# A change to a kernel

A Trainium2 kernel in raw Bass. Each change is traced through the code before it is run; then its result is given, and at the end why.

## The inputs

From the reference program:

~~~python
D_MODEL = 1024
BATCH = 1
SEQ = 512
DEPTH = 2
GRID_W = 64
CTX_LEN = 256
HEAD_DIM = 64
D_MIX = D_MODEL
A_HEADS = D_MIX // (2 * HEAD_DIM)
A_DIM = A_HEADS * HEAD_DIM
B_Q_HEADS = D_MIX // (2 * HEAD_DIM)
B_KV_HEADS = max(1, B_Q_HEADS // 4)
B_Q_DIM = B_Q_HEADS * HEAD_DIM
B_KV_DIM = B_KV_HEADS * HEAD_DIM
C_HEADS = D_MIX // HEAD_DIM
C_DIM = C_HEADS * HEAD_DIM
EVEN_SPLITS = (3 * A_DIM, A_DIM, A_HEADS, A_HEADS, A_HEADS, A_HEADS, B_Q_DIM, B_KV_DIM, B_KV_DIM)
IN_EVEN = sum(EVEN_SPLITS)
IN_ODD = 3 * C_DIM
SHORT_CONV = 3
DELTA_CHUNK = 64
Q_BLOCK = 128
NA_ROWS_MAX = 8
NA_COLS = 16
ROPE_THETA = 10000.0
N_EXPERTS = 16
EXPERT_FF = D_MODEL
EC_CAPACITY = 2
N_EVEN = (DEPTH + 1) // 2
N_ODD = DEPTH // 2
EPS = 1e-6
F32 = jnp.float32
kernel_name = 'hybrid_deltanet_gqa_natten_ecmoe_dit'
~~~

The reference program's inputs, by name, type and shape:

~~~text
x: float32 [1, 512, 1024]
c: float32 [1, 1024]
ctx: float32 [1, 256, 1024]
c_ctx: float32 [1024]
ada_w: float32 [2, 1024, 6144]
ada_b: float32 [2, 6144]
ln1_g: float32 [2, 1024]
ln2_g: float32 [2, 1024]
even_w_in: float32 [1, 1024, 2848]
even_conv_w: float32 [1, 3, 1536]
even_a_log: float32 [1, 2, 8]
even_dt_bias: float32 [1, 2, 8]
even_out_norm_g: float32 [1, 64]
even_q_norm_g: float32 [1, 64]
even_k_norm_g: float32 [1, 64]
even_w_out: float32 [1, 1024, 1024]
odd_w_in: float32 [1, 1024, 3072]
odd_rpb: float32 [1, 16, 15, 31]
odd_w_out: float32 [1, 1024, 1024]
router_w: float32 [2, 1024, 16]
expert_w_gate: float32 [2, 16, 1024, 1024]
expert_w_up: float32 [2, 16, 1024, 1024]
expert_w_down: float32 [2, 16, 1024, 1024]
final_norm_g: float32 [1024]
~~~

## The kernel

This version passes the check below. Parts that the changes do not touch are left out, as marked.

~~~python
from contextlib import ExitStack
import numpy as np
import concourse.bass as bass
from concourse import mybir
from concourse.alu_op_type import AluOpType as ALU
ACT = mybir.ActivationFunctionType
AX = mybir.AxisListType.X
F32 = mybir.dt.float32
P = 128
D = 1024
KT = D // P
CTX, LAT = 256, 512
TOK = CTX + LAT
# ... lines 14 to 16 left out
AH = 8
# ... lines 18 to 21 left out
RING = 8
# ... lines 23 to 30 left out
MODROWS = ((0, 1), (4, 3), (2, 5))
# ... lines 32 to 51 left out
def bias_windows(rpb):
    q, wi = np.meshgrid(np.arange(128), np.arange(256), indexing="ij")
    out = []
    for j in (0, 1, 3):
        qc, qr = 16 * j + q // 8, q % 8
        kc, kr = 16 * j - 8 + wi // 8, wi % 8
        first = np.clip(qc - 8, 0, 48)
        near = (kc >= first) & (kc < first + 16)
# ... lines 60 to 64 left out
def lay_out(a):
# ... lines 66 to 73 left out
    for l in range(2):
        for r in range(3):
            for q in range(4):
                first = MODROWS[r][q // 2] * 1024 + q % 2 * 512
                adab[l, 32 * q:32 * q + 2, r] = a["ada_b"][l, first:first + 512]
# ... lines 79 to 112 left out
def build(nc, t, out):
    ctx = ExitStack()
    with ctx:
# ... lines 116 to 142 left out
        def region(first, words, pattern=None, **kw):
            assert first + words <= WORK, (first, words, WORK)
            ap = work[:, first:first + words]
            return ap.rearrange(pattern, **kw) if pattern else ap
        gb_rows = nc.dram_tensor("gb_rows", [32, TOK], F32, kind="Internal").ap()
# ... lines 148 to 151 left out
        mask_rows = nc.dram_tensor("mask_rows", [2 * NT, P, AH * P], F32, kind="Internal").ap()
        beta_rows = nc.dram_tensor("beta_rows", [2 * NT, P, AH * P], F32, kind="Internal").ap()
# ... lines 154 to 156 left out
        def add(kind, *args):
            stream.append((kind, args))
# ... lines 159 to 209 left out
        def ada_gates_pe(pe, l):
# ... lines 211 to 215 left out
            for g, (w, v) in enumerate(gates_of(l)):
# ... lines 217 to 223 left out
        def ada_finish_act(act, l):
            for g, (w, v) in enumerate(gates_of(l)):
# ... lines 226 to 276 left out
        def norm_act(act, n, tiles, junk, ctx_too, w, A, ready, by_tile=False):
# ... lines 278 to 280 left out
            for i, tt in enumerate(tiles):
# ... lines 282 to 576 left out
        def gqa_pe(pe):
# ... lines 578 to 581 left out
            def scores(n):
# ... lines 583 to 591 left out
                for e, bank, first, width in parts:
# ... lines 593 to 595 left out
                    mm = pe.matmul(ps[:, bank, col:col + width], QT[half(e), c, tt * P:(tt + 1) * P],
                                   KTB[half(e), first:first + width], start=True, stop=True)
# ... lines 598 to 696 left out
                    ada_rows_dve(dve, l, r, 7)
                if n == 5:
                    ada_finish_dve(dve, 0, (1,))
                turned(n)
                if n % 4 == 0 and n >= 4:
                    heads_out(n // 4 - 1)
            ada_rows_dve(dve, 1, 2, 7)
            heads_out(NT - 1)
        def gqa_act(act):
            def exponentials(n):
                if n >= 2:
                    act.wait_ge(gq_tr, exps(n - 1))
                i, at = 2 * (n % 2), 2 * n
                if short(n):
                    for e in range(2):
                        act.wait_ge(gq_max, at + e + 1)
                        nc.scalar.activation(PB[:, n % 2, e, 0:CTX], ps[:, 2 * e, 0:CTX], ACT.Exp, bias=NEGM[:, i + e:i + e + 1],
                                             accum_out=RSUM[:, at + e:at + e + 1]).then_inc(gq_exp, 1)
                    return
                act.wait_ge(gq_max, at + 1)
                nc.scalar.activation(PB[:, n % 2, 0, 0:512], ps[:, 0, :], ACT.Exp, bias=NEGM[:, i:i + 1],
                                     accum_out=RSUM[:, at:at + 1]).then_inc(gq_exp, 1)
                act.wait_ge(gq_max, at + 2)
                nc.scalar.activation(PB[:, n % 2, 1, :], SCORES[:, TOK:2 * TOK], ACT.Exp, bias=NEGM[:, i + 1:i + 2],
                                     accum_out=RSUM[:, at + 1:at + 2]).then_inc(gq_exp, 1)
                nc.scalar.activation(PB[:, n % 2, 0, 512:TOK], ps[:, 1, 0:256], ACT.Exp, bias=NEGM[:, i:i + 1],
                                     accum_out=RINV[:, at:at + 1]).then_inc(gq_exp, 1)
            def turned(n):
                act.wait_ge(gq_tr, exps(n, 2))
                if n >= 2:
                    act.wait_ge(gq_pv, n - 1)
                width = CTX if short(n) else 512
                nc.scalar.copy(PT[:, n % 2, 1, 0:width], ps[:, 4, 0:width]).then_inc(gq_pta, 1)
            def inverses(tt):
                act.wait_ge(hd_r, tt + 1)
                if tt >= 2:
                    act.wait_ge(gq_o, tt - 1)
                nc.scalar.copy(RBG[:, tt % 2, :], ps[:, 5, :]).then_inc(hd_rb, 1)
            exponentials(0)
            for n in range(PAIRS):
                if n + 1 < PAIRS:
                    exponentials(n + 1)
                turned(n)
                if n % 4 == 3:
                    inverses(n // 4)
        XS = region(16200, 2 * XW, "p (b n) -> p b n", b=2)
        CV = region(16200 + 2 * XW, 2 * XW, "p (b n) -> p b n", b=2)
        CC = region(7168, 3 * TOK, "p (b n) -> p b n", b=3)
        QKVT = region(20900, NT * 3 * 512, "p (t n) -> p t n", t=NT)
        cv_zero, cv_x, cv_c, cv_s, cv_tr, cv_outd, cv_outa = (sem(n) for n in (
            "cv_zero", "cv_x", "cv_c", "cv_s", "cv_tr", "cv_outd", "cv_outa"))
# ... lines 748 to 762 stand in the diff
            return max(batch[-1] + 1 for batch in DECAYS if n in batch)
        def first_decay(n):
            return min(batch[0] for batch in DECAYS if n in batch)
        def conv_pe(pe):
            def back(c):
                pe.wait_ge(cv_s, c + 1)
                if c < 2:
                    pe.wait_ge(gate_ok, c + 3)
                if c >= 2:
                    pe.wait_ge(cv_outd, c - 1)
                    pe.wait_ge(cv_outa, c - 1)
                b = 4 + 2 * (c % 2)
                for tt in range(NT):
                    bank, col = (b, (tt - CT) * P) if tt >= CT else (b + 1, tt * P)
                    tr = pe.transpose(ps[:, bank, col:col + P], CC[:, c % 3, tt * P:(tt + 1) * P], IDENT)
                tr.then_inc(cv_tr, 1)
            for c in range(CONV_TILES):
                if c >= 2:
                    pe.wait_ge(cv_x, c - 1)
                w = landed(pe, U_CONV + c).rearrange("p (k n) -> p k n", k=KT)
                b = 2 * (c % 2)
                if c < 2:
                    pe.wait_ge(gate_ok, c + 1)
                for k in range(KT):
                    pe.matmul(ps[:, b + 1, 0:CTX], w[:, k, :], A[:, k, 0:CTX], start=(k == 0), stop=(k == KT - 1))
                    mm = pe.matmul(ps[:, b, :], w[:, k, :], A[:, k, LO:LO + LAT], start=(k == 0), stop=(k == KT - 1))
                mm.then_inc(w_free, 1)
                if c >= 2:
                    back(c - 2)
            back(CONV_TILES - 2)
            back(CONV_TILES - 1)
        def conv_act(act):
            act.wait_ge(gq_pv, PAIRS)
            act.wait_ge(gq_o, NT)
            act.wait_ge(g_rows, 16)
            act.wait_ge(cv_zero, 1)
            for c in range(CONV_TILES + 3):
                if c < CONV_TILES:
                    act.wait_ge(w_free, U_CONV + c + 1)
                    if c >= 2:
                        act.wait_ge(cv_c, c - 1)
                    nc.scalar.copy(XS[:, c % 2, 1:1 + CTX], ps[:, 2 * (c % 2) + 1, 0:CTX])
                    nc.scalar.copy(XS[:, c % 2, 2 + CTX:2 + TOK], ps[:, 2 * (c % 2), :]).then_inc(cv_x, 1)
                if 1 <= c <= CONV_TILES:
                    m = c - 1
                    act.wait_ge(cv_c, m + 1)
                    if m >= 3:
                        act.wait_ge(cv_tr, m - 2)
                    nc.scalar.activation(CC[:, m % 3, 0:CTX], CV[:, m % 2, 0:CTX], ACT.Silu)
                    nc.scalar.activation(CC[:, m % 3, CTX:TOK], CV[:, m % 2, CTX + 1:TOK + 1], ACT.Silu).then_inc(cv_s, 1)
                    if c == CONV_TILES - 1:
                        dnorm_roots_act(act)
                if c >= 3:
                    m = c - 3
# ... lines 817 to 828 stand in the diff
            dve.wait_ge(g_rows, 16)
            for g in (0, 1 + CTX, XW - 1):
                last = nc.vector.memset(XS[:, :, g:g + 1], 0.0)
            last.then_inc(cv_zero, 1)
            for c in range(CONV_TILES + 2):
                if c < CONV_TILES:
                    dve.wait_ge(cv_x, c + 1)
                    if c >= 2:
                        dve.wait_ge(cv_s, c - 1)
                    y, x, n = CV[:, c % 2, 0:XW - 2], XS[:, c % 2, :], XW - 2
                    step(nc.vector.tensor_scalar(y, x[:, 0:n], CW[:, c, 0:1], None, ALU.mult))
                    step(nc.vector.scalar_tensor_tensor(y, x[:, 1:n + 1], CW[:, c, 1:2], y, ALU.mult, ALU.add))
                    nc.vector.scalar_tensor_tensor(y, x[:, 2:n + 2], CW[:, c, 2:3], y, ALU.mult, ALU.add).then_inc(cv_c, 1)
                if c >= 2:
                    m = c - 2
                    dve.wait_ge(cv_tr, m + 1)
                    nc.vector.tensor_copy(QKVT[:, CT:NT, m * P:(m + 1) * P],
                                          ps[:, 4 + 2 * (m % 2), :].rearrange("p (t n) -> p t n", n=P)).then_inc(cv_outd, 1)
                if c == CONV_TILES - 2:
                    dnorm_sums_dve(dve)
                elif c == CONV_TILES - 1:
                    dnorm_roots_dve(dve, step)
                    dnorm_scale_dve(dve, 0)
                elif c >= CONV_TILES:
                    dnorm_scale_dve(dve, c - CONV_TILES + 1)
        ORDER = [(0, 0), (1, 1), (1, 0), (0, 1), (2, 0), (5, 1), (3, 0), (4, 1), (4, 0), (3, 1), (5, 0), (2, 1)]
        RUNS = [(0, 4), (4, 6), (6, 12)]
        FIRST = 4
        def heads(first, n=P):
            return region(first, 8 * n, "p (h n) -> p h n", h=8)
        WX = ring_t[:, :].rearrange("p (s h n) -> p s h n", s=8, h=8)
        RMS = [region(0, 4096, "p (s h n) -> p s h n", s=4, h=8), WX[:, 4:8]]
        GT = region(19288, 1024, "p (t n) -> p t n", t=2)
        EBS = [heads(4096), heads(5120), heads(6144), heads(19288)]
        VLO = region(7168, 1024, "p (m n) -> p m n", m=32)
        NB = region(8192, 1024, "p (c r) -> p c r", c=32)
        T64S = [H[:, 0:2, 0:512].rearrange("p t (h n) -> p t h n", h=8)] + [
            region(first, 1024, "p (t h n) -> p t h n", t=2, h=8) for first in (4096, 8192)]
        WB = region(9216, 1024, "p (i c) -> p i c", i=32)
        VUP = region(10240, 1024, "p (m n) -> p m n", m=32)
        OUTER = region(11264, 256)
        KTR = region(16200, NT * 512, "p (t q n) -> p t q n", t=NT, q=4)
        S = region(30504, 1024, "p (d q n) -> p d q n", d=2, q=4)
        DO = heads(31528, HD)
        ATB = region(5120, 2048, "p (b h n) -> p b h n", b=2, h=8)
        RR, VN = heads(7168, HD), heads(7680, HD)
        KTL = region(10240, 1024, "p (b h n) -> p b h n", b=2, h=8)
        DSS = region(20312, 96 * 3, "p (w n) -> p w n", w=3)
        DSILU = region(20600, 1)
        def DJ(tt):
            return H[:, 2 + 2 * (tt % 2):4 + 2 * (tt % 2), 0:512]
        def RM(g):
# ... lines 881 to 888 left out
        row_land, tile_out = ([sem(f"{n}{b}") for b in range(4)] for n in ("row_land", "tile_out"))
        tile_in = [sem(f"tile_in{b}") for b in range(2)]
        (dn_e, dn_rb, dn_t, dn_kt, dn_qt, dn_rm, dn_eye, dn_v, dn_wd, dn_lp, dn_la, dn_ld, dn_cp, dn_cd, dn_ktl, dn_ok, dn_ra) = (
# ... lines 892 to 905 left out
        def cp(what, i):
            first = 5 * i if first_of(i) else 5 * i - 2
            return {"ks": first + 1, "qs": first + 2, "x": 5 * i + 3, "sm": 5 * i + (4 if last_of(i) else 6),
# ... lines 909 to 964 left out
        def prep_pe(pe, g):
# ... lines 966 to 969 left out
            elif g == 2:
                pe.wait_ge(dn_ok, FIRST)
            for t_, tt in enumerate(GROUPS[g]):
# ... lines 973 to 978 left out
            for t_, tt in enumerate(GROUPS[g]):
# ... lines 980 to 1066 left out
                mm = pe.matmul(ps[:, 2 + i % 2, q * P:(q + 1) * P], qtr(tt)[:, q, :], S[:, d, q, :], start=True, stop=True)
            mm.then_inc(dn_cp, 1)
        def chunks_pe(pe, lo, hi):
            g = RUNS.index((lo, hi))
            pe.wait_ge(dn_la, lv(VAB_, g, 1))
            if g == 2:
                pe.wait_ge(dn_ld, lv2(VAB_, 1))
            if g < 2:
                pe.wait_ge(dn_rm, 8 * (g + 2))
            chunk_first_pe(pe, lo)
            for i in range(lo, hi):
                tt, d = ORDER[i]
                pe.wait_ge(dn_cd, cd("rr", i))
                if i >= 1:
                    pe.wait_ge(dn_cd, cd("vn", i - 1))
                for h in range(8):
                    mm = pe.matmul(ps[:, 4, h * HD:(h + 1) * HD], WX[:, w_slot(tt, d), h, :], RR[:, h, :],
                                   start=True, stop=True)
                mm.then_inc(dn_cp, 1)
                if i + 1 < hi:
                    chunk_first_pe(pe, i + 1)
                pe.wait_ge(dn_cd, cd("vn", i))
                pe.wait_ge(dn_ktl, i + 1)
                if i >= 1:
                    pe.wait_ge(dn_cd, cd("s", i - 1))
                for q in range(4):
                    mm = pe.matmul(ps[:, 5, q * P:(q + 1) * P],
                                   KTL[:, i % 2, 2 * q:2 * q + 2, :].rearrange("p h n -> p (h n)"),
                                   VN[:, 2 * q:2 * q + 2, :].rearrange("p h n -> p (h n)"), start=True, stop=True)
                mm.then_inc(dn_cp, 1)
                pe.wait_ge(tile_in[i % 2], 16 * (i // 2 + 1))
                for h in range(8):
                    mm = pe.matmul(ps[:, 6 + i % 2, h * HD:(h + 1) * HD], attn(i, h), VN[:, h, :],
                                   start=True, stop=True)
                mm.then_inc(dn_cp, 1)
        def dn_pe(pe):
            prep_pe(pe, 0)
            prep_pe(pe, 1)
            levels_pe(pe, 0)
            chunks_pe(pe, *RUNS[0])
            prep_pe(pe, 2)
            levels_pe(pe, 1)
            chunks_pe(pe, *RUNS[1])
            levels_pe(pe, 2, lambda: [yt_pe(pe, n) for n in range(2)])
            chunks_pe(pe, *RUNS[2])
        def pack_act(act, g):
            for s in range(4):
                act.wait_ge(dn_rm, muls(g, s) - 4)
                for b in range(4):
                    r = slice(32 * b, 32 * b + 32)
                    last = nc.scalar.copy(packed(s)[r], RM(g)[r, s, :, 32 * b:32 * b + 32])
# ... lines 1118 to 1125 stand in the diff
            last.then_inc(dn_e, 1)
        def decay_exp_act(act, n):
            act.wait_ge(dn_e, first_decay(n) + n + 1)
            nc.scalar.activation(DECAY(n), DECAY(n), ACT.Exp, scale=-1.0).then_inc(dn_e, 1)
        def turned_act(act, n):
            g, t_ = n // 2, n % 2
            tt = GROUPS[g][t_]
            act.wait_ge(dn_t, 4 * g + t_ + 1)
            nc.scalar.copy(KTR[:, tt].rearrange("p q n -> p (q n)"), ps[:, gram_bank(t_, 0), :]).then_inc(dn_kt, 1)
            nc.scalar.copy(QKVT[:, tt, 0:512], ps[:, gram_bank(t_, 0) + 1, :]).then_inc(dn_qt, 1)
        def pair_psum(rows, bank, d):
            return ps[rows, bank, d * 256:d * 256 + 256].rearrange("p (h n) -> p h n", h=8)
        def diag(v, s):
            return v.rearrange("p (t d h) n -> p d t h n", t=2, d=2)[:, s]
        def levels_act(act, g):
            t64 = T64S[g]
            act.wait_ge(dn_v, 3 * g + 2)
            if g == 1:
                act.wait_ge(tile_out[0], spilled(0, 3))
            w = WX[:, w_slots(g):w_slots(g) + 4].rearrange("p (t d) h n -> p d t h n", d=2)
            for b in range(2):
                r = slice(32 * b, 32 * b + 32)
                nc.scalar.copy(t64[r, :, :, 32 * b:32 * b + 32], diag(VLO, 0)[r])
                r = slice(64 + 32 * b, 96 + 32 * b)
                nc.scalar.copy(t64[r, :, :, 32 * b:32 * b + 32], diag(VUP, 1)[r])
            if g < 2:
                act.wait_ge(tile_out[3], spilled(3, g + 2))
            for t_ in range(2):
                act.wait_ge(dn_lp, lp(GT_, g, t_))
                if g < 2:
                    nc.scalar.activation(GT[96:128, t_, :], ps[96:128, LBANK[t_][1], :], ACT.Copy, scale=-1.0)
                nc.scalar.activation(GT[32:64, t_, :], ps[32:64, LBANK[t_][0], :], ACT.Copy, scale=-1.0).then_inc(dn_la, 1)
            act.wait_ge(dn_zero, g // 2 + 1)
            for t_ in range(2):
                act.wait_ge(dn_lp, lp(V32_, g, t_))
                if g < 2:
                    nc.scalar.copy(w[64:96, 0, t_, :, 96:128], pair_psum(slice(64, 96), LBANK[t_][1], 0))
                    nc.scalar.copy(t64[64:96, t_, :, 32:64], pair_psum(slice(64, 96), LBANK[t_][1], 1))
                    nc.scalar.copy(w[96:128, 1, t_, :, 64:96], pair_psum(slice(96, 128), LBANK[t_][1], 1))
                nc.scalar.copy(w[0:32, 0, t_, :, 32:64], pair_psum(slice(0, 32), LBANK[t_][0], 0))
                nc.scalar.copy(t64[32:64, t_, :, 0:32], pair_psum(slice(32, 64), LBANK[t_][0], 0))
                nc.scalar.copy(w[32:64, 1, t_, :, 0:32], pair_psum(slice(32, 64), LBANK[t_][0], 1)).then_inc(dn_la, 1)
            for t_ in range(2):
                for d in range(2 if g < 2 else 1):
                    act.wait_ge(dn_lp, lp(G64_, g, t_, d))
                    last = nc.scalar.activation(g64(g, 2 * t_ + d)[64:128].rearrange("p h n -> p (h n)"),
                                                ps[64:128, LBANK[t_][d], :], ACT.Copy, scale=-1.0)
                last.then_inc(dn_la, 1)
            for t_ in range(2):
                act.wait_ge(dn_lp, lp(VAB_, g, t_, 0))
                last = nc.scalar.copy(w[0:64, 0, t_, :, 64:128], ps[0:64, LBANK[t_][0], :].rearrange("p (h n) -> p h n", h=8))
                if g < 2:
                    act.wait_ge(dn_lp, lp(VAB_, g, t_, 1))
                    last = nc.scalar.copy(w[64:128, 1, t_, :, 0:64],
                                          ps[64:128, LBANK[t_][1], :].rearrange("p (h n) -> p h n", h=8))
                last.then_inc(dn_la, 1)
        def dn_act(act):
            turned_act(act, 0)
            turned_act(act, 1)
            pack_act(act, 0)
            turned_act(act, 2)
            turned_act(act, 3)
            pack_act(act, 1)
            levels_act(act, 0)
            turned_act(act, 4)
            turned_act(act, 5)
            pack_act(act, 2)
            levels_act(act, 1)
            act.wait_ge(dn_v, 8)
            for n in range(2):
                gated_square(act, n)
            gated_roots(act, 0, 2)
            levels_act(act, 2)
        def prep_dve(dve, g, step):
            for s in range(4):
                n = 4 * g + s
# ... lines 1202 to 1208 stand in the diff
                n = 4 * g + s
                dve.wait_ge(row_land[n % 4], 16 * (g + 1))
                e = EB(n).rearrange("p (b e) n -> p b e n", e=2)
                nc.vector.tensor_tensor(e, gram_view(s // 2, 1), e, ALU.mult).then_inc(dn_rm, 1)
        class Inverse:
            def __init__(self, dve, g, step):
                self.g, self.step, self.done = g, step, 0
                dve.wait_ge(dn_ra, g + 1)
                dve.wait_ge(dn_eye, 2 * (g + 1))
                blocks = H[:, 4:6, 0:512].rearrange("p t (m c) -> p c t m", c=32)
                step(nc.vector.transpose(NB.rearrange("p c (t m) -> p c t m", t=2), blocks))
            def steps(self, count):
                for j in range(self.done, min(self.done + count, 31)):
                    k = 31 - j
                    o = OUTER[:, 0:k * (j + 1)].rearrange("p (i c) -> p i c", i=k)
                    self.step(nc.vector.tensor_tensor(o, bc(NB[:, j + 1:32, j:j + 1], [P, k, j + 1]),
                                                      bc(WB[:, j:j + 1, 0:j + 1], [P, k, j + 1]), ALU.mult))
                    self.step(nc.vector.tensor_tensor(WB[:, j + 1:32, 0:j + 1], WB[:, j + 1:32, 0:j + 1], o, ALU.subtract))
                    self.done = j + 1
            def end(self):
                self.steps(31)
                nc.vector.transpose(VLO.rearrange("p m c -> p c m"), WB.rearrange("p i c -> p c i")).then_inc(dn_v, 1)
                nc.vector.transpose(VUP.rearrange("p m i -> p i m"), WB).then_inc(dn_v, 1)
        def levels_zero_dve(dve, g):
            if g == 1:
                dve.wait_ge(tile_out[0], spilled(0, 3))
            nc.vector.memset(T64S[g][0:32, :, :, 32:64], 0.0)
            nc.vector.memset(T64S[g][96:128, :, :, 0:32], 0.0).then_inc(dn_v, 1)
        def levels_dve(dve, stage):
            g, t64 = 2, T64S[2]
            w = WX[:, w_slots(g):w_slots(g) + 4].rearrange("p (t d) h n -> p d t h n", d=2)
            if stage == V32_:
                dve.wait_ge(dn_zero, g // 2 + 1)
            for t_ in range(2):
                dve.wait_ge(dn_lp, lp(stage, g, t_))
                if stage == GT_:
                    nc.vector.tensor_scalar(GT[96:128, t_, :], ps[96:128, LBANK[t_][1], :], -1.0, None, ALU.mult) \
                        .then_inc(dn_ld, 1)
                elif stage == V32_:
                    nc.vector.tensor_copy(w[64:96, 0, t_, :, 96:128], pair_psum(slice(64, 96), LBANK[t_][1], 0))
                    nc.vector.tensor_copy(t64[64:96, t_, :, 32:64], pair_psum(slice(64, 96), LBANK[t_][1], 1))
                    nc.vector.tensor_copy(w[96:128, 1, t_, :, 64:96], pair_psum(slice(96, 128), LBANK[t_][1], 1)) \
                        .then_inc(dn_ld, 1)
                elif stage == G64_:
                    nc.vector.tensor_scalar(g64(g, 2 * t_ + 1)[64:128].rearrange("p h n -> p (h n)"),
                                            ps[64:128, LBANK[t_][1], :], -1.0, None, ALU.mult).then_inc(dn_ld, 1)
                else:
                    nc.vector.tensor_copy(w[64:128, 1, t_, :, 0:64],
                                          ps[64:128, LBANK[t_][1], :].rearrange("p (h n) -> p h n", h=8)).then_inc(dn_ld, 1)
        def col(v):
            return bc(v.unsqueeze(2), [P, 8, HD])
# ... lines 1260 to 1312 left out
        def dn_dve(dve, step):
# ... lines 1314 to 1335 left out
            def beside(i):
                if i < 8:
                    gated_gain(dve, step, i - 2)
                elif i == 9:
                    gated_sums(dve, 2)
                elif i == 10:
# ... lines 1342 to 1352 left out
        def eye_pool(pool, g):
# ... lines 1354 to 1358 left out
            first = flat[:, 0:32]
            nc.gpsimd.memset(bass.AP(first.tensor, first.offset, [first.ap[0], [33, 32]]), 1.0).then_inc(dn_eye, 1)
        def decay_pool(pool, n):
            tt, d = PREP[n]
            pool.wait_ge(dn_e, decays_to(n) + n + 1)
            if n >= 1:
                pool.wait_ge(tile_out[0], 16 * n)
            beta = GB[:, tt, d, 1, :].rearrange("p (t h) -> p t h", t=2)
            nc.gpsimd.tensor_tensor(BETA, DECAY(n), bc(beta.unsqueeze(3), [P, 2, 4, P]), ALU.mult).then_inc(dn_rb, 1)
            mask = AMASK[:, d, :].unsqueeze(1).unsqueeze(1)
            nc.gpsimd.tensor_tensor(DECAY(n), DECAY(n), bc(mask, [P, 2, 4, P]), ALU.mult).then_inc(dn_rb, 1)
        def levels_pool(pool, g):
            pool.wait_ge(dn_v, 3 * g + 2)
            pool.wait_ge(dn_zero, g // 2 + 1)
            pool.wait_ge(dn_eye, 2 * min(g + 2, 3))
            w = WX[:, w_slots(g):w_slots(g) + 4].rearrange("p (t d) h n -> p d t h n", d=2)
            for b in range(4):
                r = slice(32 * b, 32 * b + 32)
                for d in range(2):
                    last = nc.gpsimd.tensor_copy(w[r, d, :, :, 32 * b:32 * b + 32], diag((VUP, VLO)[d], d)[r])
            last.then_inc(dn_wd, 1)
        def keys_pool(pool, i):
            tt, d = ORDER[i]
            if first_of(i):
                g = [lo for lo, _ in RUNS].index(i)
                pool.wait_ge(dn_la, lv(VAB_, g, 1))
                if g == 2:
                    pool.wait_ge(dn_ld, lv2(VAB_, 1))
            if i >= 2:
                pool.wait_ge(dn_cp, cp("sm", i - 2))
            k = QKVT[:, tt, 512:1024].rearrange("p (h n) -> p h n", h=8)
            nc.gpsimd.tensor_tensor(KTL[:, i % 2], k, col(v4(EK)[:, tt, d, :]), ALU.mult).then_inc(dn_ktl, 1)
        def zero_pool(first):
            nc.gpsimd.memset(ring_t[:, first * 1024:(first + 4) * 1024], 0.0).then_inc(dn_zero, 1)
        def dn_pool(pool):
            pool.wait_ge(masks_in, 32)
            for n in range(2 * NT):
                decay_pool(pool, n)
            pool.wait_ge(cv_c, CONV_TILES)
            nc.gpsimd.memset(S.rearrange("p d q n -> p (d q n)"), 0.0)
            pool.wait_ge(cv_tr, CONV_TILES)
            pool.wait_ge(tile_out[3], 16 * 2 * NT)
            eye_pool(pool, 0)
            zero_pool(0)
            eye_pool(pool, 1)
            levels_pool(pool, 0)
            for i in range(4):
                keys_pool(pool, i)
            eye_pool(pool, 2)
            levels_pool(pool, 1)
            keys_pool(pool, 4)
            keys_pool(pool, 5)
            pool.wait_ge(dn_lp, lp(G64_, 1, 1, 1))
            zero_pool(4)
            levels_pool(pool, 2)
            for i in range(6, 12):
                keys_pool(pool, i)
        yb_in = sem("yb_in")
        def grouped_turned(sp):
            sp.wait_ge(dn_lp, lp(VAB_, 2, 1, 1))
            sp.wait_ge(gq_o, NT)
            for tt in range(NT - 1):
                sp.dma_start(YT[:, tt, 0:4, :].rearrange("p k n -> p (k n)"), YC[:, tt, 512:1024]).then_inc(yb_in, 16)
# ... lines 1422 to 1449 stand in the diff
                    sp.wait_ge(dn_lp, lp(V32_, 0, 1))
                sp.dma_start(EB(n), mask_rows[n].rearrange("p (h n) -> p h n", h=8)).then_inc(row_land[n % 4], 16)
            def betas(g):
                for s in range(4):
                    sp.dma_start(RM(g)[:, s], beta_rows[4 * g + s].rearrange("p (h n) -> p h n", h=8)).then_inc(rm_in[g % 2], 16)
            def spill(n):
                sp.wait_ge(dn_rm, muls(n // 4, n % 4))
                sp.dma_start(attn_rows[n], EB(n).rearrange("p h n -> p (h n)")).then_inc(tile_out[n % 4], 16)
            def spill_group(g):
                for n in range(4 * g, 4 * g + 4):
                    spill(n)
                for n in range(4 * g, 4 * g + 4):
                    sp.wait_ge(tile_out[n % 4], spilled(n % 4, g + 1))
                    if g < 2:
                        decay(n + 4)
            def back(i):
                if i >= 2:
                    sp.wait_ge(dn_cp, cp("av", i - 2))
                to = ATB[:, i % 2].rearrange("p h n -> p (h n)").rearrange("p (t n) -> p t n", t=2)
                if i < FIRST:
                    to = H[:, 2 + 2 * (i % 2):4 + 2 * (i % 2), 0:512]
                sp.dma_start(to, attn_rows[PREP.index(ORDER[i])].rearrange("p (t n) -> p t n", t=2)) \
                    .then_inc(tile_in[i % 2], 16)
            sp.wait_ge(w_free, U_CONV + CONV_TILES)
            sp.wait_ge(tile_out[0], 16 * 2 * NT)
            sp.wait_ge(tile_out[3], 16 * 2 * NT)
            betas(0)
            for n in range(4):
                decay(n)
            betas(1)
            spill_group(0)
            spill_group(1)
            sp.wait_ge(dn_lp, lp(G64_, 0, 1, 1))
            betas(2)
            sp.wait_ge(dn_la, lv(VAB_, 0, 1))
            for i in range(FIRST):
                back(i)
            spill_group(2)
            for i in range(FIRST, 12):
                if i == 8:
                    grouped_turned(sp)
                back(i)
            sp.wait_ge(dn_cp, cp("x", 9))
            stream_units(sp, U_OUT0 + 4, U_OUT0 + 8)
            sp.wait_ge(dn_cp, cp("x", 10))
            stream_units(sp, U_OUT0 + 2, U_OUT0 + 3)
            sp.wait_ge(dn_cp, cp("av", 10))
            sp.dma_start(YT[:, NT - 1, 0:4, :].rearrange("p k n -> p (k n)"), YC[:, NT - 1, 512:1024]).then_inc(yb_in, 16)
            sp.wait_ge(dn_cp, cp("x", 11))
        og_ok, yt_tr, yt_ok, h_back, h_late, op_mm, op_ok, op_x = (sem(n) for n in (
            "og_ok", "yt_tr", "yt_ok", "h_back", "h_late", "op_mm", "op_ok", "op_x"))
# ... lines 1501 to 1503 left out
        def finished(n):
            return max(i for i, (tt, _) in enumerate(ORDER) if tt == YORDER[n]) + 1
# ... lines 1506 to 1553 left out
        def outproj0_pe(pe):
# ... lines 1555 to 1575 left out
            for j in range(2 * NT):
                if j < 4:
                    half_products(j, range(4, KT))
                elif j < 2 * NT - 1:
# ... lines 1580 to 1722 left out
        def route_act(act, l):
            root_table(act)
            for n, tt in enumerate(routed_tiles(l)):
# ... lines 1726 to 1793 left out
        LATE = [region(first, 2 * D, "p (j n) -> p j n", j=2) for first in (15360, 17408)] + [
# ... lines 1795 to 1823 left out
        NPAIR = NE // 2
# ... lines 1825 to 1933 left out
        def rows_sync(sp, l):
# ... lines 1935 to 1938 left out
            for n, i in enumerate(tiles):
# ... lines 1940 to 1967 left out
        def landings(l, p, i, u0):
            n = 24 * p + i
            s = n % SLOTS[l]
            first = u0 // RING + 3 * NPAIR * l if s < 8 else 3 if s < 12 else 6
            return first + n // SLOTS[l] + 1
# ... lines 1973 to 2117 left out
        def moe_dve(dve, l, u0, step):
# ... lines 2119 to 2151 left out
            for p in range(NPAIR):
# ... lines 2153 to 2180 left out
                elif l == 0:
# ... lines 2182 to 2288 left out
        def oproj_pe(pe):
# ... lines 2290 to 2308 left out
            for i, m in enumerate(VTILES):
                for side in range(2):
                    if side == 0:
                        if i >= 2:
                            pe.wait_ge(o_da, KT + i - 1)
                        elif i == 0:
                            pe.wait_ge(o_ac, KT)
                    elif i >= 2:
# ... lines 2317 to 2331 left out
        def oproj_act(act):
# ... lines 2333 to 2335 left out
            for i, m in enumerate(VTILES):
# ... lines 2337 to 2343 left out
        def oproj_dve(dve):
# ... lines 2345 to 2353 left out
            for i, m in enumerate(VTILES):
# ... lines 2355 to 2360 left out
        def oatt_pe(pe):
            pe.wait_ge(o_da, KT + len(VTILES))
            pe.wait_ge(o_ac, KT + len(VTILES))
            def scores(n):
# ... lines 2365 to 2368 left out
                for first, col in ((0, 0), (CTX + j * P, CTX)):
                    for e in range(2):
                        mm = pe.matmul(ps[:, b + e, col:col + 256], QO[half(e), c, j * P:(j + 1) * P],
                                       KO[half(e), c, first:first + 256], start=True, stop=True)
# ... lines 2373 to 2513 left out
            root_table(act)
            for i in range(LT):
                act.wait_ge(h_add, BACK0 + 8 * (NPAIR - 1) + 2 * i + 2)
                if i >= 2:
                    act.wait_ge(sq_ok, 3 * NT + LT + i - 1)
                nc.scalar.activation(OJUNK[:, i % 2, :], H[:, CT + i, :], ACT.Square, accum_out=stat_t[:, i:i + 1]) \
                    .then_inc(sq_ok, 1)
            act.wait_ge(sq_ok, 3 * NT + 2 * LT)
            nc.scalar.activation(stat_t[:, 8:8 + LT], stat_t[:, 0:LT], ACT.Sqrt, bias=EPSC, scale=1.0 / D).then_inc(rt_ok, 1)
        def final_dve(dve):
            dve.wait_ge(rt_ok, 2 * NT + LT + 2)
            dve.wait_ge(fin_in, 16)
            nc.vector.reciprocal(stat_t[:, 16:16 + LT], stat_t[:, 8:8 + LT]).then_inc(rc_ok, 1)
            dve.wait_ge(rc_ok, 2 * NT + LT + 2)
            for i in range(LT):
                nc.vector.scalar_tensor_tensor(FIN[:, i, :], H[:, CT + i, :], stat_t[:, 16 + i:17 + i], FING,
                                               ALU.mult, ALU.mult).then_inc(end_ok, 1)
        block = ctx.enter_context(nc.Block())
        def stream_units(sp, lo, hi):
            for u in range(lo, hi):
                kind, args = stream[u]
                if u >= RING:
                    sp.wait_ge(w_free, u - RING + 1)
                slot, sig = ring[:, u % RING, :], w_land[u % RING]
                if kind == "ada":
                    l, n = args
                    sp.dma_start(slot, ada_unit(l, n)[0]).then_inc(sig, 16)
                    if (l, n) == (0, 10):
                        sp.dma_start(rows_t[:, :], t["adab"][0]).then_inc(rows_in, 16)
                    if (l, n) == (0, 20):
                        sp.wait_ge(head_ss, NT)
                        sp.dma_start(GROW, t["adab"][0][:, 1024:1536]).then_inc(rows_in, 16)
                    if (l, n) == (0, 4):
                        sp.dma_start(H[:, 0:CT, :], t["ctx"].rearrange("(t p) d -> p t d", p=P)).then_inc(x_in, 16)
                        sp.dma_start(H[:, CT:NT, :], t["x"].rearrange("(t p) d -> p t d", p=P)).then_inc(x_in, 16)
                elif kind == "blk":
                    b, k2 = args
                    N = 2 * WIDTH[b]
                    sp.dma_start(slot[:, 0:N], t[("wrest", "wq", "wz")[b]][k2]).then_inc(sig, 16)
                    if (b, k2) == (0, 3):
                        sp.dma_start(MSUM, t["masks"].rearrange("p (d n) -> p d n", d=2)) \
                            .then_inc(masks_in, 16)
                        for dst, name in ((DTB, "dt_bias"), (ALOG, "a_log"), (GO, "go")):
                            sp.dma_start(dst, t[name].partition_broadcast(P)).then_inc(qtp_load, 16)
                        sp.dma_start(GAIN[:, 0:512].rearrange("p (h d) -> p h d", d=HD),
                                     t["gq"].partition_broadcast(P).unsqueeze(1).broadcast_to([P, 8, HD])).then_inc(qtp_load, 16)
                        sp.dma_start(GAIN[:, 512:640].rearrange("p (h d) -> p h d", d=HD),
                                     t["gk"].partition_broadcast(P).unsqueeze(1).broadcast_to([P, 2, HD])).then_inc(qtp_load, 16)
                        sp.dma_start(ROPE, t["rope"].rearrange("p (t w c) -> p t w c", t=LT, w=2)).then_inc(qtp_load, 16)
                        sp.dma_start(CW, t["cw"].rearrange("p (c w) -> p c w", w=3)).then_inc(qtp_load, 16)
                        sp.dma_start(SEL, t["sel"].rearrange("p (s m) -> p s m", s=8)).then_inc(consts_in, 16)
                elif kind == "conv":
# ... lines 2566 to 2571 stand in the diff
                    sp.dma_start(slot, t[kind][args[0]]).then_inc(sig, 16)
        @block.sync
        def _(sp):
            sp.dma_start(base_t[:, :], t["base"]).then_inc(consts_in, 16)
# ... lines 2576 to 2582 stand in the diff
            moe_sync(sp, 0)
            sp.wait_ge(mp["x_free"], 24 * NPAIR)
            stream_units(sp, U_MOE[0], len(stream))
            rows_sync(sp, 1)
            moe_sync(sp, 1)
            for i in range(LT):
                sp.wait_ge(end_ok, i + 1)
                sp.dma_start(out[i * P:(i + 1) * P, :], FIN[:, i, :]).then_inc(all_out, 16)
            sp.wait_ge(all_out, 16 * LT)
        @block.tensor
        def _(pe):
            pe.wait_ge(s_silu, 1)
            for n in range(0, 16, 2):
                landed(pe, ada_at(0, n))
                landed(pe, ada_at(0, n + 1))
                ada_matmuls(pe, 0, n, 4)
                ada_matmuls(pe, 0, n + 1, 4)
            pe.wait_ge(consts_in, 16)
            ada_finish_pe(pe, 0, (0,))
            norm_pe(pe, "n1_0", range(NT), XN, True)
            proj_pe(pe)
            btrans_pe(pe)
            gqa_pe(pe)
            pe.wait_ge(gq_exp, exps(PAIRS))
            pe.wait_ge(hd_rb, NT)
            ada_gates_pe(pe, 0)
            conv_pe(pe)
            dn_pe(pe)
            outproj0_pe(pe)
            pick_pe(pe, 0)
            moe_pe(pe, 0, U_MOE[0])
            odd_pe(pe)
            pick_pe(pe, 1)
            moe_pe(pe, 1, U_MOE[1])
        @block.vector
        def _(dve):
            step = Chain(dve, dve_step)
            nc.vector.memset(EPSC, EPS)
            nc.vector.memset(ONE, 1.0).then_inc(dve_eps, 1)
            nc.vector.memset(A[:, :, CTX:LO], 0.0)
            nc.vector.memset(A[:, :, LO + LAT:AW], 0.0)
            def modulation(dve):
                ada_rows_dve(dve, 0, 0, 4)
                ada_finish_dve(dve, 0, (0,))
            norm_rows_dve(dve, "n1_0", range(NT), XN)
            modulation(dve)
            norm_dve(dve, "n1_0", 0, A)
            proj_dve(dve)
            gates_logs_dve(dve, step)
            bnorm_dve(dve, step)
            btrans_dve(dve)
            gqa_dve(dve, step)
# ... lines 2635 to 2668 left out
        def _(pool):
# ... lines 2670 to 2675 left out
            pool.dma_start(gb_rows, ROWT[0:32, :]).then_inc(g_rows, 16)
# ... lines 2677 to 2689 left out
            pool.dma_start(FING, t["fin_g"].partition_broadcast(P)).then_inc(fin_in, 16)
# ... lines 2691 to 2701 left out
~~~

## The check

Each version is built for the chip and then run in the instruction-level simulator with its race detector on. The run must end, and the outputs must be finite and agree with the reference within bounds. A version can fail by a data race, a semaphore race, a deadlock, NaN or inf, wrong values, a read of memory that it has not written, or a refusal by the build. The simulator fills memory that was never written with NaN and refuses most reads of bytes that still belong to an earlier tile.

## Change 1, to the kernel above

~~~diff
--- before.py
+++ after.py
@@ -748,15 +748,16 @@
         GROUPS = [(0, 1), (2, 5), (3, 4)]
         PREP = [(tt, d) for pair in GROUPS for tt in pair for d in range(2)]
         AMASK = region(11520, 256, "p (d n) -> p d n", d=2)
-        DECAYS = [range(0, 5), range(5, 9), range(9, 12)]
-        ABS_AT = {0: (0, 1), 1: (2, 3, 4), 4: (5, 6), 5: (7, 8), 7: (9,), 8: (10, 11)}
-        EXP_AT = {1: DECAYS[0], 5: DECAYS[1], 8: DECAYS[2]}
-        DECAY_AT = [0, 1, 2, 3, 4, 0, 1, 3, 4, 0, 1, 2]
+        DECAYS = [range(0, 3), range(3, 5), range(5, 8), range(8, 10), range(10, 12)]
+        DECAYS_AT = {0: 0, 1: 1, 3: 2, 5: 3, 7: 4}
+        DECAY_AT = [0, 1, 2, 3, 4, 0, 1, 2, 3, 4, 0, 1]
         DECAY_BUFS = [region(first, 1024, "p (t h n) -> p t h n", t=2, h=4) for first in (9472, 10496)] + [
             H[:, 2 * i:2 * i + 2, 0:512].rearrange("p t (h n) -> p t h n", h=4) for i in range(3)]
         BETA = region(19288, 1024, "p (t h n) -> p t h n", t=2, h=4)
         dc_in = sem("dc_in")
         rm_in = [sem(f"rm_in{b}") for b in range(2)]
+        decay_in = [dc_in, rm_in[1]]
+        IN_B = 32 * sum(len(batch) for batch in DECAYS[1::2])
         def DECAY(n):
             return DECAY_BUFS[DECAY_AT[n]]
         def decays_to(n):
@@ -817,12 +818,15 @@
                     act.wait_ge(cv_tr, m + 1)
                     nc.scalar.copy(QKVT[:, 0:CT, m * P:(m + 1) * P],
                                    ps[:, 5 + 2 * (m % 2), 0:CTX].rearrange("p (t n) -> p t n", n=P)).then_inc(cv_outa, 1)
-                for n in ABS_AT.get(c, ()):
-                    decay_act(act, n)
-                for n in EXP_AT.get(c, ()):
-                    decay_exp_act(act, n)
+                if c in DECAYS_AT:
+                    b = DECAYS_AT[c]
+                    act.wait_ge(decay_in[b % 2], 32 * sum(len(batch) for batch in DECAYS[b % 2:b + 1:2]))
+                    for n in DECAYS[b]:
+                        decay_act(act, n)
+                    for n in DECAYS[b]:
+                        decay_exp_act(act, n)
                 if c == CONV_TILES - 2:
-                    act.wait_ge(tile_out[3], 16 * (DECAYS[1][-1] + 1))
+                    act.wait_ge(tile_out[3], 16 * (DECAYS[3][-1] + 1))
                     dnorm_act(act)
         def conv_dve(dve, step):
             dve.wait_ge(gq_pv, PAIRS)
@@ -1118,8 +1122,6 @@
             last.then_inc(dn_ra, 1)
         def decay_act(act, n):
             tt, d = PREP[n]
-            if n in [batch[0] for batch in DECAYS]:
-                act.wait_ge(dc_in, 32 * decays_to(n))
             for h in range(8):
                 e = DECAY(n)[:, h // 4, h % 4, :]
                 last = nc.scalar.activation(e, e, ACT.Abs, bias=GB[:, tt, d, 0, h:h + 1], scale=-1.0)
@@ -1202,7 +1204,7 @@
                 if s % 2 == 0:
                     dve.wait_ge(dn_t, 4 * g + s // 2 + 3)
                 if s == 0:
-                    dve.wait_ge(rm_in[g % 2], 64 * (g // 2 + 1))
+                    dve.wait_ge(rm_in[g % 2], 64 * (g // 2 + 1) + (IN_B if g == 1 else 0))
                 r = RM(g)[:, s].rearrange("p (b e) n -> p b e n", e=2)
                 nc.vector.tensor_tensor(r, gram_view(s // 2, 0), r, ALU.mult).then_inc(dn_rm, 1)
             for s in range(4):
@@ -1422,28 +1424,29 @@
             sp.wait_ge(dn_cp, cp("x", 5))
             stream_units(sp, U_OUT0, U_OUT0 + 1)
             stream_units(sp, U_OUT0 + 3, U_OUT0 + 4)
-        def decays_in(sp, batch):
-            for n in batch:
+        def decays_in(sp, b):
+            for n in DECAYS[b]:
                 tt, d = PREP[n]
                 for half in range(2):
                     first = 16 * d + 4 * half
-                    sp.dma_start(DECAY(n)[:, half], gb_rows[first:first + 4, tt * P:(tt + 1) * P].partition_broadcast(P))                         .then_inc(dc_in, 16)
+                    sp.dma_start(DECAY(n)[:, half], gb_rows[first:first + 4, tt * P:(tt + 1) * P].partition_broadcast(P)) \
+                        .then_inc(decay_in[b % 2], 16)
         def decays_first(sp):
             sp.wait_ge(gq_pv, PAIRS)
             sp.wait_ge(gq_o, NT)
             sp.dma_start(AMASK, t["masks"].rearrange("p (d n) -> p d n", d=2)).then_inc(masks_in, 16)
             sp.wait_ge(g_rows, 16)
-            decays_in(sp, DECAYS[0])
-        def decays_sync(sp):
-            for b, batch in enumerate(DECAYS):
-                for n in batch:
-                    sp.wait_ge(dn_rb, 2 * n + 1)
-                    sp.dma_start(beta_rows[n].rearrange("p (t h n) -> p t h n", t=2, h=4), BETA).then_inc(tile_out[0], 16)
-                    sp.wait_ge(dn_rb, 2 * n + 2)
-                    sp.dma_start(mask_rows[n].rearrange("p (t h n) -> p t h n", t=2, h=4), DECAY(n)).then_inc(tile_out[3], 16)
-                if b + 1 < len(DECAYS):
-                    sp.wait_ge(tile_out[3], 16 * (batch[-1] + 1))
-                    decays_in(sp, DECAYS[b + 1])
+            decays_in(sp, 0)
+            decays_in(sp, 1)
+        def decays_out(sp, b):
+            for n in DECAYS[b]:
+                sp.wait_ge(dn_rb, 2 * n + 1)
+                sp.dma_start(beta_rows[n].rearrange("p (t h n) -> p t h n", t=2, h=4), BETA).then_inc(tile_out[0], 16)
+                sp.wait_ge(dn_rb, 2 * n + 2)
+                sp.dma_start(mask_rows[n].rearrange("p (t h n) -> p t h n", t=2, h=4), DECAY(n)).then_inc(tile_out[3], 16)
+            if b + 2 < len(DECAYS):
+                sp.wait_ge(tile_out[3], 16 * (DECAYS[b][-1] + 1))
+                decays_in(sp, b + 2)
         def dn_sync(sp):
             def decay(n):
                 if n == 11:
@@ -2566,6 +2569,8 @@
                     sp.dma_start(slot, t["wconv"][args[0]]).then_inc(sig, 16)
                     if args[0] == 7:
                         decays_first(sp)
+                    elif args[0] == 9:
+                        decays_out(sp, 0)
                 elif kind in ("wout0", "wout1", "wv"):
                     sp.dma_start(slot, t[kind][args[0] * P:(args[0] + 1) * P, :]).then_inc(sig, 16)
                 else:
@@ -2576,7 +2581,8 @@
             sp.dma_start(cT, t["cT"]).then_inc(small_in, 16)
             sp.dma_start(lnT_t[:, :], t["lnT"]).then_inc(small_in, 16)
             stream_units(sp, 0, U_OUT0)
-            decays_sync(sp)
+            for b in range(1, len(DECAYS)):
+                decays_out(sp, b)
             dn_sync(sp)
             stream_units(sp, U_OUT0 + 1, U_OUT0 + 2)
             rows_sync(sp, 0)
~~~

### Trace

1. The hunks, in order.
 - Line 748: `DECAYS` goes from three batches (5, 4, 3) to five (3, 2, 3, 2, 2). `DECAYS_AT` replaces `ABS_AT` and `EXP_AT`. `DECAY_AT` gets new slots for n=7..11. `decay_in = [dc_in, rm_in[1]]` and `IN_B` are new.
 - Line 817: ACT waits for a batch's loads, then does all Abs and all Exp. The wait before `dnorm_act` uses `DECAYS[3][-1]`.
 - Line 1118: the old `dc_in` wait in `decay_act` goes.
 - Line 1202: the DVE wait on `rm_in[1]` gains `IN_B`.
 - Line 1422: `decays_in` takes a batch number; two batches are loaded at the start; `decays_sync` becomes `decays_out(sp, b)`.
 - Line 2566: `decays_out(sp, 0)` runs after conv unit 9.
 - Line 2576: `decays_out` for b=1..4 runs after the stream.

2. Batches and slots. n=0,1,2 use slots 0,1,2; n=3,4 use 3,4; n=5,6,7 use 0,1,2; n=8,9 use 3,4; n=10,11 use 0,1. Does any load overwrite a slot still being stored? Batch 2 loads after `sp.wait_ge(tile_out[3], 16 * (DECAYS[b][-1] + 1))` with b=0, which is 48: three mask stores, and only three were issued. Batch 3 loads after 80, with five issued. Batch 4 loads after 128, with eight issued. Each of these waits equals everything issued so far, so it names complete stores. The slots are safe on the load side.

3. Load counts. For b=0, `DECAYS[0:1:2]` has 3 entries, so ACT waits `dc_in` 96. For b=1, 64 on `rm_in[1]`. For b=2, 192 on `dc_in`. For b=3, 128 on `rm_in[1]`. For b=4, 256 on `dc_in`. Each decay has two DMAs of 16, so the totals match. Could a later load fill an earlier count? Batch 2 is issued only after batch 0 has gone through ACT, Pool and the stores, hence after ACT's wait for 96. Batches 1 and 3, and 2 and 4, are tied in the same way. Batches 0 and 1 are in flight together but on different semaphores. This closes.

4. `rm_in[1]` afterwards. `IN_B` is 32 * (2 + 2) = 128. `betas(1)` adds 64, and the DVE at g=1 waits 64 + 128 = 192. `betas(1)` comes after `sp.wait_ge(tile_out[3], 16 * 2 * NT)`, so after ACT's wait for 128. g=0 and g=2 stay on `rm_in[0]` with 64 and 128. Any other user of these semaphores would be in omitted lines.

5. The `dn_e` arithmetic. Batch 0: Abs gives 1,2,3 and Exp gives 4,5,6. Pool n=0 waits `decays_to(0) + 0 + 1` = 4, the first Exp. Exp n=0 waits 0+0+1 = 1. Batch 1: Abs 7,8 and Exp 9,10; Pool n=3 waits 5+3+1 = 9. Batch 2: Abs 11..13, Exp 14..16; Pool n=5 waits 8+5+1 = 14. Batch 4: Abs 21,22, Exp 23,24; Pool n=10 waits 12+10+1 = 23. Exp n=10 waits 10+10+1 = 21. All are consistent, and ACT is the only engine seen adding to `dn_e` here.

6. Can moving `decays_out(sp, 0)` into the stream deadlock? It stops SP after unit 9 until `dn_rb` reaches 6. Unit 9 needs `w_free` U_CONV+2, so conv tiles 0 and 1, which take units 0 and 1 and have no `cv_x` wait. ACT at c=0 needs tile 0 and then batch 0, already issued after unit 7. Pool needs `masks_in` 32, also issued by then, and `tile_out[0]` 16n from SP's beta stores. No visible step needs units 10 or 11, so SP goes on. Units 10 and 11 then need tiles 2 and 3, whose `cv_x` comes from ACT trips 0 and 1. Work that Pool does before `dn_pool` is omitted.

7. ACT trips c=3, 5, 7 wait for batches 2, 3, 4. Batch 2 is issued inside the unit 9 block; batch 3 after `decays_out(1)`, fed by ACT c=1; batch 4 after `decays_out(2)`, fed by ACT c=3. The chain goes forward only. At c=10, ACT waits for `tile_out[3]` 160, the stores through n=9, fed by ACT c=5. No cycle appears.

8. Is the count 160 exact? Mask stores n=8 and n=9 are in `decays_out(3)`. Its closing wait is under `if b + 2 < len(DECAYS)`, which is 5 < 5, false. So SP goes straight from issuing mask store 9 to `decays_out(4)`, where mask store 10 also adds 16 to `tile_out[3]`. The question is whether store 10 is held until store 9 has landed.

9. What holds store 10: `sp.wait_ge(dn_rb, 2 * n + 2)` with n=10, so 22. Pool raises that after `dn_e` 24-or-less values from ACT c=7 and after `pool.wait_ge(tile_out[0], 16 * n)` = 160. That last count is beta stores 0..9, a different semaphore from the mask stores. Mask store 9 was issued after beta store 9, so beta 9 landing says nothing about it. Nor does anything make store 10 wait for ACT's c=10: its inputs come from c=7.

10. Does the shared SP queue order them? The Trainium skill's DMA page says completion is not FIFO per issuing engine, that up to 16 SDMA engines finish independently, and that with two DMAs in flight on one semaphore a wait can be met by the later one's early increments. Numbers: stores 0..8 give 144; store 9 gives 12 of its 16, store 10 gives 4; the sum is 160 with store 9 incomplete. ACT's `act.wait_ge(tile_out[3], 16 * (DECAYS[3][-1] + 1))` passes.

11. Was that so before? The old wait was 16*9 = 144, the end of `DECAYS[1]`. The old loop, with b=1, waited `tile_out[3]` 144 itself before loading the last batch, so stores 9..11 could not add until the first nine were complete. There the count was unambiguous. Waiting on the penultimate batch while the loop looks ahead by two batches loses that fence.

12. Consequence: the wait exists to free something for `dnorm_act`, whose body is omitted. Store 9 reads slot 4, `H[:, 4:6, 0:512]`; if `dnorm_act` writes there, a data race would follow from the same cause. The ambiguous wait comes first and needs no unseen line.

13. Remaining places. The final SP waits for 192 on `tile_out[0]` and `tile_out[3]` equal all twelve stores. BETA reuse is held by `tile_out[0]` 16n, with store n not issued until Pool passes that wait. These close.

14. Weighing: slots, load counts, `dn_e` and progress all close. One fault remains: ACT's wait for 160 on `tile_out[3]` can be met by increments of mask store 10 in place of store 9's, because the last fence is skipped for b=3. A race detector sees an unordered increment against that wait whatever the timing. The forecast is a semaphore race, with a data race on slot 4 as the less likely first report.

Verdict before the run: it fails with a semaphore race (chance of passing: 12 in 100).

### Result

The version failed with a semaphore race.

~~~text
SemaphoreRace: Activation (I-14476) waits for semaphore $182 tile_out3 >= 160, which can be met by SP (I-367) (incremented it to 144), SP (I-371) (incremented it to 160) and also by SP (I-367) (incremented it to 144), SP (I-371) (incremented it to 160), SP (I-379) (incremented it to 192): on hardware the wait may pass after either.
~~~

## Trying a fix

Steps 8 to 10 found it: I-371, to 160, is mask store 9. The message's other set adds I-379, to 192, which is mask store 11, not step 10's store 10; both are issued without the fence. SP must wait for 160 before issuing either, so `decays_out` must wait after every batch.

~~~diff
--- before.py
+++ after.py
@@ -1445,6 +1445,6 @@
                 sp.wait_ge(dn_rb, 2 * n + 2)
                 sp.dma_start(mask_rows[n].rearrange("p (t h n) -> p t h n", t=2, h=4), DECAY(n)).then_inc(tile_out[3], 16)
+            sp.wait_ge(tile_out[3], 16 * (DECAYS[b][-1] + 1))
             if b + 2 < len(DECAYS):
-                sp.wait_ge(tile_out[3], 16 * (DECAYS[b][-1] + 1))
                 decays_in(sp, b + 2)
         def dn_sync(sp):
~~~

After batch 3, SP waits for 160, all that has been issued by then, so stores 10 and 11 are ordered after the increments that ACT counts. After batch 4 it waits for 192, which `dn_sync` waits for anyway. Both waits need only stores already issued, so no cycle arises. No count or slot changes. The remaining risk is a second fault in left-out lines, such as the body of `dnorm_act`, hidden by the first report. Chance of passing: 87 in 100.

The patched version passed the check.

The run confirms that the fence after batch 3 removes the race; the patched version was not run on a chip. The patch cures the fault. It gives up the overlap of batch 4's stores with mask store 9 in flight. "must wait after every batch" is too strong: only batch 3 lacked a needed wait, since batches 0 to 2 had theirs and `dn_sync` itself waits for 192. Nor is SP's wait for 160 the only safe order: stores 10 and 11 could also have been ordered after ACT's own wait.

## Why change 1 failed

Among DMAs that add to one semaphore, an increment that a wait did not count is safe only when it is ordered after that wait or after the increments that it counted; mask store 10 was ordered after neither. The message's set with store 11 also holds store 9's I-371, but the printed code puts store 10 in that position. It agrees with the Trainium skill's DMA page: two DMAs in flight on one semaphore can satisfy a wait before the first has landed. A chip can thus pass early. What `dnorm_act` would then overwrite is left out; it may be the part of H that store 9 still reads.

Before the change, `decays_sync` waited for the same 144 as ACT before it loaded the last batch, and that held back stores 9 to 11.

The trace in hindsight. The real cause was reached. Steps 8 to 11 decided it, and they hold. The trace's example was store 10; by count the message names store 11. Step 12's possible data race on slot 4 rested on the omitted `dnorm_act`; the patched version orders ACT's wait after store 9, and its run reported no such race. Step 6 left omitted Pool work open; the patched version keeps `decays_out(sp, 0)` in the stream and shows no deadlock.

To carry over. When a change moves a wait on a shared semaphore, or the work that increments it, check that every increment which the wait does not count is ordered after that wait or after the increments that it counts. Check the last batches too, where a conditional fence may be skipped.
